# A change to a kernel

A Trainium2 kernel in Tile. Each change is traced through the code before it is run; then its result is given, and at the end why.

## The inputs

From the reference program:

~~~python
D_MODEL = 1024
BATCH = 1
SEQ = 512
DEPTH = 1
CHUNK = 64
N_MEM = 256
A_HEADS = 8
A_HEAD_DIM = 64
A_WIDTH = A_HEADS * A_HEAD_DIM
DECAY_LORA = 64
AAA_LORA = 64
GATE_LORA = 128
LNX_EPS = 64e-5
B_BLOCKS = 8
B_WIDTH = 512
B_BLOCK_DIM = B_WIDTH // B_BLOCKS
B_CONV = 4
LRU_C = 8.0
X_HEADS = 4
X_HEAD_DIM = D_MODEL // X_HEADS
D_FF = 2816
FFN_CONV = 3
NORM_EPS = 1e-6
RWKV_COLS = 3 * A_WIDTH + DECAY_LORA + AAA_LORA + GATE_LORA
P_IN = RWKV_COLS + 2 * B_WIDTH + 2 * D_MODEL
kernel_name = "hybrid_rwkv7_rglru_gated_block"
~~~

The reference program's inputs, by name, type and shape:

~~~text
x: float32 [1, 512, 1024]
mem: float32 [1, 256, 1024]
norm_mix_g: float32 [1, 1024]
w_in: float32 [1, 1024, 4864]
b_in: float32 [1, 4864]
mu_shift: float32 [1, 1792]
w0: float32 [1, 512]
w_lora_up: float32 [1, 64, 512]
a0: float32 [1, 512]
a_lora_up: float32 [1, 64, 512]
g_lora_up: float32 [1, 128, 512]
k_k: float32 [1, 512]
k_a: float32 [1, 512]
r_k: float32 [1, 8, 64]
lnx_g: float32 [1, 512]
lnx_b: float32 [1, 512]
w_branch_a: float32 [1, 512, 1024]
conv_b_w: float32 [1, 4, 512]
conv_b_b: float32 [1, 512]
w_rg_a: float32 [1, 8, 64, 64]
b_rg_a: float32 [1, 512]
w_rg_x: float32 [1, 8, 64, 64]
b_rg_x: float32 [1, 512]
lru_lambda: float32 [1, 512]
w_branch_b: float32 [1, 512, 1024]
w_mix_out: float32 [1, 1024, 1024]
norm_x_g: float32 [1, 1024]
norm_mem_g: float32 [1, 1024]
w_cq: float32 [1, 1024, 1024]
w_ckv: float32 [1, 1024, 2048]
w_co: float32 [1, 1024, 1024]
norm_ffn_g: float32 [1, 1024]
w_ffn_in: float32 [1, 1024, 5632]
ffn_conv_w: float32 [1, 3, 2816]
ffn_conv_b: float32 [1, 2816]
w_ffn_out: float32 [1, 2816, 1024]
norm_final_g: float32 [1024]
~~~

## The kernel

This version passes the check below. Parts that the changes do not touch are left out, as marked.

~~~python
import math
from contextlib import ExitStack
import concourse.bass as bass
import concourse.tile as tile
from concourse import mybir
from concourse._compat import with_exitstack
F32 = mybir.dt.float32
F32R = mybir.dt.float32r
AF = mybir.ActivationFunctionType
ALU = mybir.AluOpType
AX = mybir.AxisListType
PSUM = bass.MemoryType.PSUM
DRAM = bass.MemoryType.DRAM
P = 128
T = 512
D = 1024
KB = D // P
NMEM = 256
NH = 8
HD = 64
NC = T // HD
NPAIR = NH // 2
FB = 2816 // P
C0 = math.exp(-0.5)
IN_RWKV = [12, 13, 4, 5, 0, 1, 8, 9, 6, 7, 2, 3, 10, 11]
IN_REST = [22, 23, 24, 25, 26, 27, 28, 29, 30, 31, 32, 33, 34, 35, 36, 37, 14, 15, 16, 17, 18, 19, 20, 21]
NEARLY = 3
IN_ORDER = IN_RWKV + IN_REST
PV_LAYOUT = [
# ... lines 30 to 33 left out
PV = {}
# ... lines 35 to 38 left out
NPV = _o
NCONST = 2 * P + T + P
@with_exitstack
def hybrid_block_kernel(ctx: ExitStack, tc: tile.TileContext, xT_d, mT_d, pv_d, cst_d, win_d, wk_d, wv_d,
                        lup_d, gup_d, rga_d, rgx_d, wba_d, wbb_d, wmix_d, wq_d, wo_d, wfi_d, wfo_d, out_d):
    nc = tc.nc
    V, S, PE = nc.vector, nc.scalar, nc.tensor
    wp = ctx.enter_context(tc.tile_pool(name="wp", bufs=3))
    cp = ctx.enter_context(tc.tile_pool(name="cp", bufs=1))
    big = ctx.enter_context(tc.tile_pool(name="big", bufs=1))
    pmm = ctx.enter_context(tc.tile_pool(name="pmm", bufs=3, space=PSUM))
    prg_ctx = ExitStack()
    prg = prg_ctx.enter_context(tc.tile_pool(name="prg", bufs=1, space=PSUM))
    prw_ctx = ExitStack()
    prw = prw_ctx.enter_context(tc.tile_pool(name="prw", bufs=4, space=PSUM))
    dr = ctx.enter_context(tc.tile_pool(name="dr", bufs=1, space=DRAM))
    def mm_ps(name):
        return pmm.tile([P, T], F32, tag="mm", name=name)
    def rw_ps(name, pool=None, tag="rw", **kw):
        return (pool or prw).tile([P, T], F32, tag=tag, name=name, **kw)
    pv = cp.tile([P, NPV], F32, name="pv")
    cst = cp.tile([P, NCONST], F32, name="cst")
# ... lines 61 to 63 left out
    scmask = cst[:, 2 * P + T:]
    def par(name, i, n=1):
        o = PV[name][0]
        return pv[:, o + i:o + i + n]
    def parall(name):
        o, w = PV[name]
        return pv[:, o:o + w]
    wdma = []
    def stream(dram, name, between=None, order=None):
        for g in order or range(dram.shape[0]):
            with tc.high_priority():
                raw = wp.tile([P, 1024], F32, tag="wr", name=f"{name}_r{g}", bufs=4)
                n = 1024 if between is None else 512
                for o in range(0, 1024, n):
# ... lines 78 to 81 left out
                    elif len(wdma) == 1:
                        tc.add_manual_dep(ins.ins, wdma[0].ins.name, mybir.DependencyInfo(
                            mybir.DependencyClass.NoSync, mybir.DependencyReason.DATA), reason="order of the loads")
                between = None
                wdma.append(ins)
                hi = wp.tile([P, 1024], F32R, tag="wh", name=f"{name}_h{g}")
                lo = wp.tile([P, 1024], F32R, tag="wl", name=f"{name}_l{g}")
                for o in range(0, 1024, n):
                    S.copy(hi[:, o:o + n], raw[:, o:o + n])
                    V.tensor_tensor(lo[:, o:o + n], raw[:, o:o + n], hi[:, o:o + n].bitcast(F32), ALU.subtract)
            yield hi, lo
    def stream_quarters(srcs, name):
        for g in range(0, len(srcs), 2):
            with tc.high_priority():
                raw = wp.tile([P, 1024], F32, tag="wr", name=f"{name}_r{g // 2}", bufs=4)
                for i in range(2):
                    wdma.append(nc.sync.dma_start(raw[:, i * T:(i + 1) * T], srcs[g + i]))
                hi = wp.tile([P, 1024], F32R, tag="wh", name=f"{name}_h{g // 2}")
                lo = wp.tile([P, 1024], F32R, tag="wl", name=f"{name}_l{g // 2}")
                S.copy(hi, raw)
                V.tensor_tensor(lo, raw, hi.bitcast(F32), ALU.subtract)
            for i in range(2):
                sl = slice(i * T, (i + 1) * T)
                yield hi[:, sl], lo[:, sl]
    class Units:
        def __init__(self, dram, name, order=None):
            self.dram, self.name, self.it, self.left = dram, name, None, 0
            self.order = order
        def fill(self, between=None):
            if self.it is None:
                self.it = stream(self.dram, self.name, between, self.order)
            self.hi, self.lo = next(self.it)
            self.left, self.i = 8, 0
        def next(self):
            if self.left == 0:
                self.fill()
            i = self.i
            self.i += 1
            self.left -= 1
            return self.hi[:, i * P:(i + 1) * P], self.lo[:, i * P:(i + 1) * P]
    def sum_exact(ps, blocks, src, pool, tag, name, **kw):
        hi = pool.tile(list(src.shape), F32R, tag=tag, name=f"{name}_h", **kw)
        lo = pool.tile(list(src.shape), F32R, tag=tag, name=f"{name}_l", **kw)
        S.copy(hi, src)
        V.tensor_tensor(lo, src, hi.bitcast(F32), ALU.subtract)
        PE.matmul(ps, blocks, hi, start=True, stop=False)
        PE.matmul(ps, blocks, lo, start=False, stop=True)
    def mm3(ps, lh, ll, rh, rl, start, stop, **kw):
        PE.matmul(ps, lh, rh, start=start, stop=False, **kw)
        PE.matmul(ps, lh, rl, start=False, stop=False, **kw)
        PE.matmul(ps, ll, rh, start=False, stop=stop, **kw)
    def dense(ps, units, rhs, nkb):
        for kb in range(nkb):
            wh, wl = units.next()
            rh, rl = rhs(kb)
            mm3(ps, wh, wl, rh, rl, kb == 0, kb == nkb - 1)
    class Split:
        def __init__(self, name):
            self.t = [big.tile([P, KB, T], F32R, tag=f"act16_{i}", name=f"{name}_{i}") for i in range(2)]
        def __getitem__(self, key):
            return self.t[key[1]][(key[0],) + tuple(key[2:])]
    eps = cp.tile([P, 4], F32, name="eps")
    ones = cp.tile([P, P], F32, name="ones")
    V.memset(ones, 1.0)
    bonesr = cp.tile([P, P], F32R, name="bonesr")
# ... lines 147 to 150 left out
    def ln_exp_set():
        return tc.keep_in_program_order(S.preload_act_table_set("natural_log_exp_and_others"))
    def rsqrt(out, src, scale, bias, load=True):
        if load:
            ins = ln_exp_set()
            with tc.issue_after(ins.ins):
                S.activation(out, src, AF.Ln, scale=scale, bias=bias)
                S.activation(out, out, AF.Exp, scale=-0.5)
        else:
            S.activation(out, src, AF.Ln, scale=scale, bias=bias)
            S.activation(out, out, AF.Exp, scale=-0.5)
    class Tables:
        SETS = {AF.Ln: "natural_log_exp_and_others", AF.Exp: "natural_log_exp_and_others",
                AF.Sigmoid: "sigmoid_and_others", AF.Tanh: "sigmoid_and_others",
                AF.Gelu_apprx_tanh: "gelu_apprx_tanh_and_others"}
        def __init__(self):
            self.last = self.set = None
        def queue(self, f):
            if self.last is None:
                self.last = tc.keep_in_program_order(f())
            else:
                with tc.issue_after(self.last.ins):
                    self.last = f()
        def __call__(self, out, src, func, **kw):
            if self.SETS[func] != self.set:
                self.set = self.SETS[func]
                self.queue(lambda: S.preload_act_table_set(self.set))
            self.queue(lambda: S.activation(out, src, func, **kw))
        def rsqrt(self, out, src, scale, bias):
            self(out, src, AF.Ln, scale=scale, bias=bias)
            self(out, out, AF.Exp, scale=-0.5)
    def newton(y, v, t, scale, bias):
        V.tensor_scalar(t, v, scale, bias, ALU.mult, ALU.add)
        V.tensor_tensor(t, t, y, ALU.mult)
        V.tensor_tensor(t, t, y, ALU.mult)
        V.tensor_scalar(t, t, -0.5, 1.5, ALU.mult, ALU.add)
        V.tensor_tensor(y, y, t, ALU.mult)
    def rstd_bc(out, ssq, n, pool=None, scratch=None, load=True, **kw):
        ps = rw_ps("rs_ps", pool, **kw)
        PE.matmul(ps[:, :n], ones, ssq, start=True, stop=True)
        rsqrt(out, ps[:, :n], 1.0 / D, eps[:, 0:1], load)
        if scratch is not None:
            newton(out, ps[:, :n], scratch, 1.0 / D, 1e-6)
    dK = dr.tile([KB, P, NMEM], F32, name="dK")
    dV = dr.tile([2, P, D], F32, name="dV")
    h2 = Split("hT2")
    with tc.tile_pool(name="p0", bufs=1, reuse_waits="tile") as p0:
        ln_exp_set()
        mraw = p0.tile([P, KB, NMEM], F32, name="mraw")
        xraw = p0.tile([P, KB, T], F32, name="xraw")
        def load_m(q):
            with tc.high_priority():
                tc.keep_in_program_order(
                    nc.sync.dma_start(mraw[:, 2 * q:2 * q + 2, :], mT_d[:, 2 * q:2 * q + 2, :]))
# ... lines 205 to 208 left out
        m2 = p0.tile([P, 2, KB, NMEM], F32R, name="m2")
        mss = p0.tile([P, NMEM], F32, name="mss")
        msq = [p0.tile([P, NMEM], F32, tag="msq", name=f"msq{k}", bufs=2) for k in range(KB)]
# ... lines 212 to 220 left out
        rm = p0.tile([P, NMEM], F32, name="rm")
        rmt = p0.tile([P, NMEM], F32, name="rmt")
        rstd_bc(rm, mss, NMEM, scratch=rmt)
        rmc = p0.tile([P, 2], F32, name="rmc")
# ... lines 225 to 229 left out
        for m in range(KB):
# ... lines 231 to 235 left out
            kt = p0.tile([P, NMEM], F32, tag="kt", name=f"kt{m}", bufs=4)
            V.tensor_tensor(kt, ps[:, :NMEM], rm, ALU.mult)
            nc.gpsimd.dma_start(dK[m], kt)
        xss = p0.tile([P, T], F32, name="xss")
        for k in range(KB):
            if k == 0:
                S.activation(xss, xraw[:, k, :], AF.Square)
            else:
                xsq = p0.tile([P, T], F32, tag="xsq", name=f"xsq{k}", bufs=2)
                S.activation(xsq, xraw[:, k, :], AF.Square)
                V.tensor_tensor(xss, xss, xsq, ALU.add)
        def x_norm():
            rx = p0.tile([P, T], F32, name="rx")
            rstd_bc(rx, xss, T, prg, tag="rg")
            for k in range(KB):
                hf32 = p0.tile([P, T], F32, tag="hf32", name=f"hf32_{k}", bufs=2)
                V.scalar_tensor_tensor(hf32, xraw[:, k, :], par("nmix", k), rx, ALU.mult, ALU.mult)
                S.copy(h2[:, 0, k, :], hf32)
                V.tensor_tensor(h2[:, 1, k, :], hf32, h2[:, 0, k, :].bitcast(F32), ALU.subtract)
        st = stream(wv_d, "wv")
        for hf in range(2):
# ... lines 257 to 267 left out
            for i in range(2):
                vt = p0.tile([P, T], F32, tag="vt", name=f"vt{hf}_{i}", bufs=2)
# ... lines 270 to 273 left out
        dp = cp.tile([P, 80], F32, name="dp")
# ... lines 275 to 315 left out
    dG = dr.tile([16, P, T], F32, name="dG")
    dBo = dr.tile([4, P, T], F32, name="dBo")
    dM = dr.tile([NH * NC, HD, HD], F32, name="dM")
    dZ = dr.tile([2, NH * NC, 32, 32], F32, name="dZ")
    dZt = dr.tile([NH * NC, 32, 32], F32, name="dZt")
    def quarter(m, r, c):
        return wfi_d[2 * m + r - 1, :, (c - 1) * T:c * T]
    NQ = 2
    SLOT = {"s1": 0, "s2": 1, "s4": 2, "s3": 3}
    dS = [dr.tile([NQ, P, 4, T], F32, name=f"dS{b}") for b in range(FB // NQ)]
    def w_sums():
        for b in range(FB // NQ):
            def a(r, c):
                w = wfi_d[2 * NQ * b:2 * NQ * (b + 1)].rearrange("(n r) p f -> r p n f", r=2)
                return w[r - 1, :, :, (c - 1) * T:c * T]
            def s(name):
                return dS[b][:, :, SLOT[name], :].rearrange("n p f -> p n f")
            def put(out, src, **kw):
                tc.keep_in_program_order(nc.gpsimd.dma_start(out, src, **kw))
            put(s("s1"), a(2, 1))
            put(s("s3"), a(2, 1))
            put(s("s1"), a(2, 2), accum_op=ALU.add)
            put(s("s3"), a(1, 1), accum_op=ALU.add)
            put(s("s2"), s("s1"))
            put(s("s2"), a(1, 1), accum_op=ALU.add)
            put(s("s4"), s("s2"))
            put(s("s4"), a(1, 2), accum_op=ALU.add)
    pa_ctx = ExitStack()
    pa = pa_ctx.enter_context(tc.tile_pool(name="pa", bufs=1, reuse_waits="tile"))
    BZ = pa.tile([P, NPAIR * NC, P], F32, tag="AR", name="BZ")
    KBt = big.tile([P, NPAIR, 2 * NC + 1, HD], F32, tag="x16", name="KBt")
    vT = pa.tile([P, NPAIR, T], F32, name="vT")
    AK = pa.tile([P, 2, NPAIR * NC, P], F32, tag="SC", name="AK")
    PC = pa.tile([P, NPAIR, NC], F32, name="PC")
    tp_ctx = ExitStack()
    tp = tp_ctx.enter_context(tc.tile_pool(name="tp", bufs=1, reuse_waits="tile"))
    rg = tp.tile([P, 2, 4, P], F32, name="rg")
    nc.gpsimd.memset(rg, 0.0)
    w_sums()
    for i, dd in enumerate((rga_d, rgx_d)):
        for e in range(2):
            with tc.issue_after(wdma[-1].ins):
                nc.sync.dma_start(rg[e * HD:(e + 1) * HD, i, :, e * HD:(e + 1) * HD],
                                  dd.rearrange("(b e) i j -> e i b j", e=2)[e])
    sgx = tp.tile([P, T], F32, name="sgx")
    pp_ctx = ExitStack()
    pp = pp_ctx.enter_context(tc.tile_pool(name="pp", bufs=1, reuse_waits="tile"))
    lraw = [pp.tile([P, T], F32, tag="pk", name=f"lraw{i}", bufs=2) for i in range(2)]
    lhi = pp.tile([P, 2, T], F32R, name="lhi")
    llo = pp.tile([P, T], F32R, name="llo")
    half = (slice(0, HD), slice(HD, P))
    for i in range(2):
        with tc.issue_after(wdma[-1].ins):
            nc.sync.dma_start(lraw[i], lup_d[i])
    uin = Units(win_d, "win")
    def inproj(i):
        ps = mm_ps(f"in_ps{i}")
        dense(ps, uin, lambda kb: (h2[:, 0, kb, :], h2[:, 1, kb, :]), KB)
        return ps
    def evac_shift(ps, blk, out):
        q = pp.tile([P, T], F32, tag="q", name=f"q{blk}", bufs=2)
        V.tensor_copy(q[:, 0:1], qb[:, blk:blk + 1])
        S.activation(q[:, 1:T], ps[:, 0:T - 1], AF.Identity, scale=par("mu", blk), bias=par("b_in", blk))
        V.scalar_tensor_tensor(out, ps, omu[:, blk:blk + 1], q, ALU.mult, ALU.add)
    tab = Tables()
    twpa = pp.tile([P, T], F32, tag="pr", name="twpa", bufs=2)
    evac_shift(inproj(12), 12, twpa)
    tab(twpa[0:64, :], twpa[0:64, :], AF.Tanh)
    pwa = [pp.tile([P, T], F32R, name=f"pwa{i}") for i in range(2)]
# ... lines 385 to 393 left out
    def prep(j):
        sl = slice(j * P, (j + 1) * P)
        psw, psa = rw_ps(f"psw{j}"), rw_ps(f"psa{j}")
        for i, ps in enumerate((psw, psa)):
# ... lines 398 to 400 left out
        L = pp.tile([P, T], F32, tag="L", name=f"L{j}")
        tab(L, psw, AF.Sigmoid, bias=par("w0", j))
        at = pp.tile([P, T], F32, tag="at", name=f"at{j}")
        tab(at, psa, AF.Sigmoid, bias=par("a0", j))
        V.tensor_tensor_scan(L, smask, L, 0.0, ALU.mult, ALU.add)
        Pp = pp.tile([P, NC, HD + 1], F32, tag="Pp", name=f"Pp{j}")
        V.memset(Pp[:, :, 0:1], 1.0)
        tab(Pp[:, :, 1:], L.rearrange("p (c t) -> p c t", t=HD), AF.Exp, scale=-C0)
        tab(L, L, AF.Exp, scale=C0)
        V.tensor_copy(PC[:, j, :], Pp[:, :, HD])
        return at, L, Pp
    def prep2(j, pk, pr, at, Pi, Pp):
        c3 = lambda a: a.rearrange("p (c t) -> p c t", t=HD)
        kk = pp.tile([P, T], F32, tag="kk", name=f"kk{j}")
        S.activation(kk, pk, AF.Copy, scale=par("k_k", j))
        sq = pp.tile([P, T], F32, tag="q", name=f"sq{j}", bufs=2)
        S.activation(sq, kk, AF.Square)
        ps = rw_ps(f"ss{j}")
        PE.matmul(ps, bones, sq, start=True, stop=True)
# ... lines 420 to 427 left out
        S.activation(at, at, AF.Identity, scale=par("k_a", j), bias=oka[:, j:j + 1])
# ... lines 429 to 434 left out
    def bonus(j, pk, pr):
        V.scalar_tensor_tensor(pr, pr, par("r_k", j), pk, ALU.mult, ALU.mult)
        ps = rw_ps(f"bo{j}")
        PE.matmul(ps, bones, pr, start=True, stop=True)
        V.tensor_tensor(pr, ps, vT[:, j, :], ALU.mult)
        S.activation(pr, pr, AF.Identity, bias=par("lnx_b", j))
        nc.scalar.dma_start(dBo[j], pr)
    def kb_cols(j, e, c):
        return KBt[half[e], j, 2 * c + 1 - e:2 * c + 3 - e, :].rearrange("p a t -> p (a t)")
# ... lines 444 to 459 left out
    def gate_block(b):
        ps = inproj(22 + b)
        sg = tp.tile([P, T], F32, tag="st", name=f"gs{b}", bufs=2)
        tab(sg, ps, AF.Sigmoid, bias=par("b_in", 22 + b))
        nc.scalar.dma_start(dG[b], sg)
    for jp in range(2):
        js = (2 * jp, 2 * jp + 1)
        pks, prs = {}, {}
        for j in js:
            pks[j] = pp.tile([P, T], F32, tag="pk", name=f"pk{j}", bufs=2)
            evac_shift(inproj(4 + j), 4 + j, pks[j])
        for j in js:
            prs[j] = pp.tile([P, T], F32, tag="pr", name=f"pr{j}", bufs=2)
# ... lines 473 to 485 left out
    pq = pq_ctx.enter_context(tc.tile_pool(name="pq", bufs=1, reuse_waits="tile"))
    YB = pq.tile([P, 4, T], F32, name="YB")
    with tc.tile_pool(name="pz", bufs=1, reuse_waits="tile") as pz:
        Nm = pz.tile([P, 32, 32], F32, name="Nm")
        Zt = pz.tile([P, 32, 32], F32, name="Zt")
        Zn = pz.tile([P, 32, 32], F32, name="Zn")
        zz = pz.tile([P, 31 * 31], F32, name="zz")
# ... lines 493 to 508 left out
    pz = pz_ctx.enter_context(tc.tile_pool(name="pza", bufs=1, reuse_waits="tile"))
    ZA = pz.tile([P, 2, 32, 32], F32, name="ZA")
# ... lines 511 to 517 left out
    for g in range(4):
# ... lines 519 to 525 left out
        Hs = pz.tile([P, 16, 32], F32, tag="Hs", name=f"Hs{g}", bufs=2)
# ... lines 527 to 541 left out
    pch = pch_ctx.enter_context(tc.tile_pool(name="pch", bufs=1, space=PSUM, reuse_waits="tile"))
    ch_ctx = ExitStack()
    ch = ch_ctx.enter_context(tc.tile_pool(name="ch", bufs=1, reuse_waits="tile"))
    gup = ch.tile([P, T], F32, name="gup")
# ... lines 546 to 549 left out
    def ch_ps(name, tag):
        return pch.tile([P, T], F32, tag=tag, name=name)
    def rows_v(c):
        UV = ch.tile([P, 2, NPAIR, HD], F32, tag="UV", name=f"UV{c}", bufs=2)
        ps = ch_ps(f"vr{c}", "kv")
# ... lines 555 to 563 left out
        vm = ch.tile([P, NPAIR], F32, tag="vm", name=f"vm{c}", bufs=2)
# ... lines 565 to 570 left out
    def rows_kb(c):
        KBr = ch.tile([P, 2, NPAIR, HD], F32, tag="KBr", name=f"KBr{c}", bufs=2)
        for e in range(2):
            ps = ch_ps(f"kbr{c}_{e}", ("kv", "s")[e])
            for j in range(NPAIR):
                PE.transpose(ps[:, j * HD:(j + 1) * HD], kb_cols(j, e, c), ident[half[e], half[e]])
            S.copy(KBr[:, e], j3(ps[:, 0:256]))
        return KBr
    def pc_b(c):
        return PC[:, :, c].unsqueeze(2).to_broadcast([P, NPAIR, HD])
    def chunk(c, UV, KBr, SP):
# ... lines 582 to 588 left out
        Xs = ch.tile([P, NPAIR, HD], F32, tag="Xs", name=f"Xs{c}", bufs=2)
# ... lines 590 to 615 left out
        if not last:
            nKB = rows_kb(c + 1)
            Sn = ch.tile([P, NPAIR, HD], F32, tag="Sn", name=f"Sn{c}", bufs=2)
# ... lines 619 to 625 left out
        if c < NC - 2:
            SP = ch.tile([P, NPAIR, HD], F32, tag="SP", name=f"SP{c}", bufs=2)
# ... lines 628 to 638 left out
    ya2 = pa.tile([P, 2, 4, T], F32R, tag="AR", name="ya2")
    def group_norm(hf, jp, ps, psg):
        n = T // 2
        ts = slice(hf * n, (hf + 1) * n)
        js = slice(2 * jp, 2 * jp + 2)
        nm = f"{hf}_{jp}"
        bo = ch.tile([P, 2, n], F32, tag="bo", name=f"bo{nm}", bufs=2)
        nc.scalar.dma_start(bo, dBo[js, :, ts].rearrange("j p t -> p j t"))
        y2 = ch.tile([P, 2, n], F32, tag="y2", name=f"y2{nm}", bufs=2)
# ... lines 648 to 659 left out
        V.tensor_tensor(yT[:, js, ts], y2, g3, ALU.mult)
    def split_ya(hf, jp):
        ts = slice(hf * 256, (hf + 1) * 256)
        js = slice(2 * jp, 2 * jp + 2)
        S.copy(ya2[:, 0, js, ts], yT[:, js, ts])
        V.tensor_tensor(ya2[:, 1, js, ts], yT[:, js, ts], ya2[:, 0, js, ts].bitcast(F32), ALU.subtract)
    def px_gates(b):
        ps = inproj(14 + b)
        xb = tp.tile([P, T], F32, tag="xb", name=f"xb{b}", bufs=2)
        S.activation(xb, ps, AF.Identity, scale=par("cbw", 12 + b), bias=cbias[:, b:b + 1])
# ... lines 670 to 677 left out
        ga = tp.tile([P, T], F32, tag="ga", name=f"ga{b}", bufs=2)
        gx = tp.tile([P, T], F32, tag="gx", name=f"gx{b}", bufs=2)
        tab(ga, psa, AF.Sigmoid, bias=par("b_ga", b))
        tab(gx, psx, AF.Sigmoid, bias=par("b_gx", b))
        V.tensor_tensor(xb, xb, gx, ALU.mult)
        tab(gx, ga, AF.Tanh, scale=c4[:, b:b + 1])
        return b, xb, ga, gx
    def px_scan(b, xb, ga, gx):
        tab(ga, ga, AF.Exp, scale=c8[:, b:b + 1])
        tab(gx, gx, AF.Ln, bias=eps[:, 2:3])
        tab(gx, gx, AF.Exp, scale=0.5)
        V.scalar_tensor_tensor(gx, ga, 1.0, gx, ALU.add, ALU.mult)
        V.memset(gx[:, 0:1], 1.0)
        V.tensor_tensor(xb, xb, gx, ALU.mult)
        V.tensor_tensor_scan(YB[:, b, :], ga, xb, 0.0, ALU.mult, ALU.add)
    def py_block(b):
        ps = inproj(18 + b)
        ge = tp.tile([P, T], F32, tag="st", name=f"ge{b}", bufs=2)
        with tc.high_priority():
            tab(ge, ps, AF.Gelu_apprx_tanh, bias=par("b_in", 18 + b))
            V.tensor_tensor(YB[:, b, :], YB[:, b, :], ge, ALU.mult)
# ... lines 699 to 720 left out
    yb2 = big.tile([P, 2, 4, T], F32R, tag="act16_0", name="yb2")
    mB = big.tile([P, KB, T], F32, tag="act16_1", name="mB")
# ... lines 723 to 728 left out
    for m in range(KB):
        gb = tp.tile([P, T], F32, tag="st", name=f"gb{m}", bufs=2)
# ... lines 731 to 736 left out
    mg2 = pa.tile([P, 2, KB, T], F32R, tag="SC", name="mg2")
    pm_ctx = ExitStack()
    pm = pm_ctx.enter_context(tc.tile_pool(name="pm", bufs=2, reuse_waits="tile"))
    ua = Units(wba_d, "wba")
    for m in range(KB):
        ga = pm.tile([P, T], F32, tag="ga", name=f"gta{m}")
# ... lines 743 to 749 left out
    xr = big.tile([P, KB, T], F32, tag="x16", name="xr")
    hx = Split("hx")
    ssx = cp.tile([P, T], F32, tag="ssq", name="ssx")
    def residual(ps, m, prev, ssq, hout, gname, pool, first):
        V.tensor_tensor(xr[:, m, :], ps, prev, ALU.add)
        g = par(gname, m)
        S.activation(hout[:, 0, m, :], xr[:, m, :], AF.Identity, scale=g)
        V.scalar_tensor_tensor(hout[:, 1, m, :], xr[:, m, :], g, hout[:, 0, m, :].bitcast(F32),
                               ALU.mult, ALU.subtract)
        if first:
            S.activation(ssq, xr[:, m, :], AF.Square)
        else:
            sq = pool.tile([P, T], F32, tag="rsq", name=f"rsq_{gname}{m}", bufs=2)
            S.activation(sq, xr[:, m, :], AF.Square)
            V.tensor_tensor(ssq, ssq, sq, ALU.add)
    um = Units(wmix_d, "wmix")
    for m in range(KB):
        xin = pm.tile([P, T], F32, tag="xin", name=f"xin{m}")
        nc.scalar.dma_start(xin, xT_d[:, m, :])
        ps = mm_ps(f"mix_ps{m}")
        dense(ps, um, lambda kb: (mg2[:, 0, kb, :], mg2[:, 1, kb, :]), KB)
        residual(ps, m, xin, ssx, hx, "nx", pm, m == 0)
    pm_ctx.close()
    pa_ctx.close()
    prg_ctx.close()
    pb_ctx = ExitStack()
    pb = pb_ctx.enter_context(tc.tile_pool(name="pb", bufs=1, reuse_waits="tile"))
    rxc = pb.tile([P, 4], F32, name="rxc")
    nrx = pb.tile([P, 4], F32, name="nrx")
    pat_ctx = ExitStack()
    pat = pat_ctx.enter_context(tc.tile_pool(name="pat", bufs=1, space=PSUM, reuse_waits="tile"))
    psc = rw_ps("rxc_ps", pat, "sc", bufs=2)
    for i in range(4):
        PE.matmul(psc[:, i:i + 1], ssx[:, i * P:(i + 1) * P], ones[:, 0:1], start=True, stop=True)
# ... lines 784 to 787 left out
    o2 = pb.tile([P, 2, KB, T], F32R, name="o2")
    pk_ctx = ExitStack()
    pk = pk_ctx.enter_context(tc.tile_pool(name="pk", bufs=1, reuse_waits="tile"))
    K2 = pk.tile([P, 2, KB, NMEM], F32R, name="K2")
    V2 = pk.tile([P, 2, 2, D], F32R, name="V2")
    for i in range(2):
        kv = pk.tile([P, 4, NMEM], F32, tag="kv", name=f"kvk{i}")
        ks = slice(4 * i, 4 * i + 4)
        nc.scalar.dma_start(kv, dK[ks].rearrange("m p n -> p m n"))
        S.copy(K2[:, 0, ks], kv)
        V.tensor_tensor(K2[:, 1, ks], kv, K2[:, 0, ks].bitcast(F32), ALU.subtract)
    for i in range(2):
        kv = pk.tile([P, D], F32, tag="kv", name=f"kvv{i}")
        nc.scalar.dma_start(kv, dV[i])
        S.copy(V2[:, 0, i], kv)
        V.tensor_tensor(V2[:, 1, i], kv, V2[:, 0, i].bitcast(F32), ALU.subtract)
    uq = Units(wq_d, "wq")
    def q_head(hd):
        q2 = pk.tile([P, 2, 2, T], F32R, tag="q2", name=f"q2_{hd}", bufs=2)
        for i in range(2):
            ps = mm_ps(f"q_ps{hd}_{i}")
            dense(ps, uq, lambda kb: (hx[:, 0, kb, :], hx[:, 1, kb, :]), KB)
            S.copy(q2[:, 0, i, :], ps)
            V.tensor_tensor(q2[:, 1, i, :], ps, q2[:, 0, i, :].bitcast(F32), ALU.subtract)
        return q2
    def attend(hd, q2):
        prT = pk.tile([P, 2, 2, T], F32R, tag="prT", name=f"prT{hd}", bufs=2)
        prps = [rw_ps(f"prT_ps{hd}_{i}", pat, "prT", bufs=2) for i in range(2)]
        for tt in range(4):
            sl = slice(tt * P, (tt + 1) * P)
            ps = rw_ps(f"sc_ps{hd}_{tt}", pat, "sc", bufs=2)
            for i in range(2):
                kb = 2 * hd + i
                PE.matmul(ps[:, :NMEM], q2[:, 0, i, sl], K2[:, 0, kb, :], start=(i == 0), stop=False)
                PE.matmul(ps[:, :NMEM], q2[:, 0, i, sl], K2[:, 1, kb, :], start=False, stop=False)
                PE.matmul(ps[:, :NMEM], q2[:, 1, i, sl], K2[:, 0, kb, :], start=False, stop=(i == 1))
            st = pk.tile([P, 4], F32, tag="smst", name=f"smst{hd}_{tt}", bufs=4)
            V.tensor_reduce(st[:, 0:1], ps[:, :NMEM], AX.X, ALU.max)
            V.tensor_tensor(st[:, 1:2], st[:, 0:1], nrx[:, tt:tt + 1], ALU.mult)
            ex = pk.tile([P, NMEM], F32, tag="ex", name=f"ex{hd}_{tt}", bufs=3)
# ... lines 828 to 850 left out
    H = T // 2
    pr = ctx.enter_context(tc.tile_pool(name="pr", bufs=1, side="right", reuse_waits="tile"))
    hq = [big.tile([P, 2, 2, 4, H], F32R, tag=f"act16_{i}", name=f"hq{i}") for i in range(2)]
    hop = [hq[0][:, 0], hq[0][:, 1], hq[1][:, 0], hq[1][:, 1]]
    hop += [pr.tile([P, 2, 4, H], F32R, tag=f"hr{i}", name=f"hr{i}") for i in range(3)]
    hop = dict(zip(("B11", "b1", "b2", "B22", "b3", "B21", "b4"), hop))
    ssf = cp.tile([P, T], F32, tag="ssq", name="ssf")
    def split_op(names, src, i):
        for k, n in enumerate(names):
            sl = slice(k * H, (k + 1) * H)
            S.copy(hop[n][:, 0, i, :], src[:, sl])
            V.tensor_tensor(hop[n][:, 1, i, :], src[:, sl], hop[n][:, 0, i, :].bitcast(F32), ALU.subtract)
    ph_ctx = ExitStack()
    ph = ph_ctx.enter_context(tc.tile_pool(name="ph", bufs=2, reuse_waits="tile"))
    order = [0, 4, 1, 5, 2, 6, 3, 7]
    uo = Units(wo_d, "wo", order)
    for m in order:
        ps = mm_ps(f"co_ps{m}")
        dense(ps, uo, lambda kb: (o2[:, 0, kb, :], o2[:, 1, kb, :]), KB)
        V.tensor_tensor(xr[:, m, :], ps, xr[:, m, :], ALU.add)
        h = ph.tile([P, T], F32, tag=f"h{m // 4}", name=f"h{m}")
        S.activation(h, xr[:, m, :], AF.Identity, scale=par("nffn", m))
        i = m % 4
        if m < 4:
            h1 = h
            split_op(("B11",), h, i)
            b1 = ph.tile([P, H], F32, tag="b1", name=f"b1_{i}")
            V.tensor_tensor(b1, h[:, 0:H], h[:, H:T], ALU.subtract)
            split_op(("b1",), b1, i)
        else:
            bs = ph.tile([P, 3 * H], F32, tag="bs", name=f"bs{i}")
# ... lines 882 to 885 left out
            split_op(("b2",), b2, i)
            split_op(("B21", "B22"), h, i)
            split_op(("b3", "b4"), bs[:, H:], i)
        if m == 0:
            S.activation(ssf, xr[:, m, :], AF.Square)
        else:
            sq = ph.tile([P, T], F32, tag="rsq", name=f"rsq_nffn{m}")
            S.activation(sq, xr[:, m, :], AF.Square)
            V.tensor_tensor(ssf, ssf, sq, ALU.add)
    ph_ctx.close()
    pb_ctx.close()
    pat_ctx.close()
    pc = ctx.enter_context(tc.tile_pool(name="pc", bufs=2, reuse_waits="tile"))
    pf = ctx.enter_context(tc.tile_pool(name="pf", bufs=1, space=PSUM, reuse_waits="tile"))
    rf = pc.tile([P, T], F32, name="rf", bufs=1)
    first, rest = ("A11", "s1"), ("s2", "s4", "s3", "A12", "A22")
    plan = [(0, first), (1, first), (0, rest), (1, rest)]
    for m in range(2, FB):
        plan += [(m, first), (m, rest)]
    def source(m, n):
        if n[0] == "A":
            return quarter(m, int(n[1]), int(n[2]))
        return dS[m // NQ][m % NQ, :, SLOT[n], :]
    wq = stream_quarters([source(m, n) for m, ns in plan for n in ns], "wfi")
    RHS = {"A11": "B11", "s1": "b1", "s2": "b2", "s4": "B22", "s3": "b3", "A12": "B21", "A22": "b4"}
    def product(n, out, start):
        wh, wl = next(wq)
        b = hop[RHS[n]]
        for i in range(4):
            sl = slice(i * P, (i + 1) * P)
            mm3(out, wh[:, sl], wl[:, sl], b[:, 0, i, :], b[:, 1, i, :], start and i == 0, i == 3, skip_group_check=not start)
    NEARLY_G = FB - 14
    g2, graw, st = [], {}, {}
    for m, ns in plan:
        if ns is first:
            X, YZ = mm_ps(f"fx_ps{m}"), rw_ps(f"fyz_ps{m}", pf, "fu", bufs=3)
            sn = pc.tile([P, T], F32, tag="sn", name=f"sn{m}")
            p5 = pc.tile([P, H], F32, tag="p5", name=f"p5_{m}")
            st[m] = X, YZ, sn, p5
            X = X[:, 0:H]
            product("A11", X, True)
            S.copy(sn[:, 0:H], X)
            product("s1", YZ[:, H:T], True)
            S.copy(p5, YZ[:, H:T])
            if m == 1:
                rstd_bc(rf, ssf, T, pf)
            continue
        X, YZ, sn, p5 = st.pop(m)
        X = X[:, 0:H]
        product("s2", X, False)
        S.copy(sn[:, H:T], X)
        product("s4", YZ[:, H:T], False)
        product("s3", X, False)
        V.tensor_tensor(p5, X, p5, ALU.add)
        product("A12", YZ[:, 0:H], True)
        product("A22", X, False)
        s = pc.tile([P, T], F32, tag="s", name=f"fs{m}")
        V.tensor_tensor(s, YZ, sn, ALU.add)
        V.tensor_tensor(s, s, rf, ALU.mult)
        ac = pc.tile([P, T], F32, tag="ac", name=f"fa{m}")
        S.activation(ac, s, AF.Identity, scale=par("fcw", 44 + m), bias=par("fcb", m))
        for k in range(1, 3):
            V.scalar_tensor_tensor(ac[:, k:], s[:, 0:T - k], par("fcw", 22 * (2 - k) + m), ac[:, k:],
                                   ALU.mult, ALU.add)
        S.activation(ac, ac, AF.Gelu_apprx_tanh)
        if m < NEARLY_G:
            out = s
        else:
            out = graw[m] = pc.tile([P, T], F32, name=f"graw{m}", bufs=1)
        V.scalar_tensor_tensor(out[:, 0:H], X, -1.0, ac[:, 0:H], ALU.mult, ALU.mult)
        V.scalar_tensor_tensor(out[:, H:T], p5, -1.0, ac[:, H:T], ALU.mult, ALU.mult)
        if m < NEARLY_G:
            g = pc.tile([P, 2, T], F32R, name=f"g2_{m}", bufs=1)
            S.copy(g[:, 0, :], out)
            V.tensor_tensor(g[:, 1, :], out, g[:, 0, :].bitcast(F32), ALU.subtract)
            g2.append(g)
    gl = [big.tile([P, 4, 2, T], F32R, tag=f"act16_{i}", name=f"gl{i}") for i in range(2)]
    late = [t[:, k] for t in gl for k in range(4)]
    for i in range(3):
        t = pr.tile([P, 2, 2, T], F32R, tag=f"hr{i}", name=f"gr{i}")
        late += [t[:, 0], t[:, 1]]
    for m in range(NEARLY_G, FB):
        g = late[m - NEARLY_G]
        S.copy(g[:, 0, :], graw[m])
        V.tensor_tensor(g[:, 1, :], graw[m], g[:, 0, :].bitcast(F32), ALU.subtract)
        g2.append(g)
    uf = Units(wfo_d, "wfo")
    ln_exp_set()
    sso = cp.tile([P, T], F32, tag="ssq", name="sso")
    ro = pc.tile([P, T], F32, name="ro", bufs=1)
    def ffn_out(ps, m, ts, pts):
        n = ts.stop - ts.start
        t1 = pc.tile([P, T], F32, tag="s", name=f"t1_{m}_{ts.start}")
        V.tensor_tensor(t1[:, :n], ps[:, pts], rf[:, ts], ALU.mult)
        V.tensor_tensor(xr[:, m, ts], t1[:, :n], xr[:, m, ts], ALU.add)
        sq = sso if m == 0 else pc.tile([P, T], F32, tag="ac", name=f"t2_{m}_{ts.start}")
        S.activation(sq[:, :n], xr[:, m, ts], AF.Square)
        S.activation(xr[:, m, ts], xr[:, m, ts], AF.Identity, scale=par("nfin", m))
        if 0 < m < KB - 1:
            V.tensor_tensor(sso[:, ts], sso[:, ts], sq[:, :n], ALU.add)
        return sq[:, :n]
    for m in range(KB - 1):
        ps = mm_ps(f"fo_ps{m}")
        dense(ps, uf, lambda kb: (g2[kb][:, 0, :], g2[kb][:, 1, :]), FB)
        ffn_out(ps, m, slice(0, T), slice(0, T))
    last = [uf.next() for _ in range(FB)]
    for hf in range(2):
        ts = slice(hf * 256, (hf + 1) * 256)
        ps = mm_ps(f"fol_ps{hf}")
        for kb in range(FB):
            mm3(ps[:, :256], last[kb][0], last[kb][1], g2[kb][:, 0, ts], g2[kb][:, 1, ts], kb == 0, kb == FB - 1)
        step = 128 if hf else 256
        for o in range(0, 256, step):
            ts = slice(hf * 256 + o, hf * 256 + o + step)
            sq = ffn_out(ps, KB - 1, ts, slice(o, o + step))
            pss = rw_ps(f"rs_ps{ts.start}", pf, "fu", bufs=3)
            PE.matmul(pss[:, :step], ones, sso[:, ts], start=True, stop=False)
            PE.matmul(pss[:, :step], ones, sq, start=False, stop=True)
            rsqrt(ro[:, ts], pss[:, :step], 1.0 / D, eps[:, 0:1], load=False)
            nb = 4 if hf else 2
            for m in range(0, KB, nb):
                ms = slice(m, m + nb)
                V.tensor_tensor(xr[:, ms, ts], xr[:, ms, ts],
                                ro[:, ts].unsqueeze(1).to_broadcast([P, nb, step]), ALU.mult)
                nc.sync.dma_start(out_d[:, ms, ts], xr[:, ms, ts])
def _lay(inputs):
    import numpy as np
    I = {k: np.asarray(v) for k, v in inputs.items()}
    f = np.float32
    def cols(w, kdim, order=None):
        k, m = w.shape
        u = w.reshape(k // P, P, m // P, P).transpose(2, 0, 1, 3)
        if order is not None:
            u = u[order]
        u = u.reshape(-1, 8, P, P).transpose(0, 2, 1, 3)
        return np.ascontiguousarray(u.reshape(-1, P, 1024))
    def vec(a):
        return a.reshape(-1, P).T
# ... lines 1024 to 1047 left out
    return [
# ... lines 1049 to 1053 left out
        ("lup", c(np.stack([np.tile(I[k][0], (2, 1)) for k in ("w_lora_up", "a_lora_up")]))),
# ... lines 1055 to 1060 left out
def kernel(**inputs):
# ... lines 1062 to 1066 left out
    for name, a in _lay(inputs):
        arrays[f"in_{name}"] = a
        args.append(nc.dram_tensor(f"in_{name}", a.shape, mybir.dt.from_np(a.dtype), kind="ExternalInput").ap())
    args.append(nc.dram_tensor("out", (P, KB, T), F32, kind="ExternalOutput").ap())
# ... lines 1071 to 1076 left out
~~~

## The check

Each version is built for the chip and then run in the instruction-level simulator with its race detector on. The run must end, and the outputs must be finite and agree with the reference within bounds. A version can fail by a data race, a semaphore race, a deadlock, NaN or inf, wrong values, a read of memory that it has not written, or a refusal by the build. The simulator fills memory that was never written with NaN and refuses most reads of bytes that still belong to an earlier tile. Tile gives a tile its slot at its first write; tiles of one tag take their slots in the order in which the code first writes them, while other ready work may be reordered; a deadlock over slots is found when the kernel is built. The race detector takes semaphore waits and drains, with what follows from them, as order. Queue order serves between TensorE's matmuls and transposes, except in the row-tile case below; on another engine it does not order a compute instruction's write after an earlier compute instruction's read, whatever the distance. It also counts as data races, when nothing orders them, two engines on one PSUM bank and 32-partition quadrant, reads included; two matmuls from different row tiles of one tiling mode into one bank and quadrant; and two Pool instructions in which different Q7 cores both read or both write the same 16 partitions, the cores being counted from each operand's start partition. A wait on an engine's compute instruction covers its earlier compute instructions. Most reads of SBUF or PSUM bytes last written under another tensor's name are refused, padding included.

## Change 1, to the kernel above

~~~diff
--- before.py
+++ after.py
@@ -1,5 +1,6 @@
 import math
 from contextlib import ExitStack
+from itertools import islice
 import concourse.bass as bass
 import concourse.tile as tile
 from concourse import mybir
@@ -46,7 +47,8 @@
     wp = ctx.enter_context(tc.tile_pool(name="wp", bufs=3))
     cp = ctx.enter_context(tc.tile_pool(name="cp", bufs=1))
     big = ctx.enter_context(tc.tile_pool(name="big", bufs=1))
-    pmm = ctx.enter_context(tc.tile_pool(name="pmm", bufs=3, space=PSUM))
+    pmm_ctx = ExitStack()
+    pmm = pmm_ctx.enter_context(tc.tile_pool(name="pmm", bufs=3, space=PSUM))
     prg_ctx = ExitStack()
     prg = prg_ctx.enter_context(tc.tile_pool(name="prg", bufs=1, space=PSUM))
     prw_ctx = ExitStack()
@@ -91,18 +93,16 @@
                     V.tensor_tensor(lo[:, o:o + n], raw[:, o:o + n], hi[:, o:o + n].bitcast(F32), ALU.subtract)
             yield hi, lo
     def stream_quarters(srcs, name):
-        for g in range(0, len(srcs), 2):
+        for g, src in enumerate(srcs):
             with tc.high_priority():
-                raw = wp.tile([P, 1024], F32, tag="wr", name=f"{name}_r{g // 2}", bufs=4)
-                for i in range(2):
-                    wdma.append(nc.sync.dma_start(raw[:, i * T:(i + 1) * T], srcs[g + i]))
-                hi = wp.tile([P, 1024], F32R, tag="wh", name=f"{name}_h{g // 2}")
-                lo = wp.tile([P, 1024], F32R, tag="wl", name=f"{name}_l{g // 2}")
+                raw = wp.tile([P, 2, T], F32, tag="wr", name=f"{name}_r{g}", bufs=4)
+                wdma.append(nc.sync.dma_start(raw, src))
+                hi = wp.tile([P, 2, T], F32R, tag="wh", name=f"{name}_h{g}")
+                lo = wp.tile([P, 2, T], F32R, tag="wl", name=f"{name}_l{g}")
                 S.copy(hi, raw)
                 V.tensor_tensor(lo, raw, hi.bitcast(F32), ALU.subtract)
             for i in range(2):
-                sl = slice(i * T, (i + 1) * T)
-                yield hi[:, sl], lo[:, sl]
+                yield hi[:, i], lo[:, i]
     class Units:
         def __init__(self, dram, name, order=None):
             self.dram, self.name, self.it, self.left = dram, name, None, 0
@@ -127,14 +127,22 @@
         PE.matmul(ps, blocks, hi, start=True, stop=False)
         PE.matmul(ps, blocks, lo, start=False, stop=True)
     def mm3(ps, lh, ll, rh, rl, start, stop, **kw):
-        PE.matmul(ps, lh, rh, start=start, stop=False, **kw)
+        first = PE.matmul(ps, lh, rh, start=start, stop=False, **kw)
         PE.matmul(ps, lh, rl, start=False, stop=False, **kw)
         PE.matmul(ps, ll, rh, start=False, stop=stop, **kw)
-    def dense(ps, units, rhs, nkb):
+        return first
+    sums = iter(())
+    def sum_behind(ins, n=1):
+        for put in islice(sums, n):
+            tc.add_manual_dep(tc.keep_in_program_order(put()).ins, ins.ins.name, mybir.DependencyInfo(
+                mybir.DependencyClass.Sync, mybir.DependencyReason.DATA), reason="pace of the sums")
+    def dense(ps, units, rhs, nkb, nsum=0):
         for kb in range(nkb):
             wh, wl = units.next()
             rh, rl = rhs(kb)
-            mm3(ps, wh, wl, rh, rl, kb == 0, kb == nkb - 1)
+            ins = mm3(ps, wh, wl, rh, rl, kb == 0, kb == nkb - 1)
+            if nsum and kb % (nkb // nsum) == 0:
+                sum_behind(ins)
     class Split:
         def __init__(self, name):
             self.t = [big.tile([P, KB, T], F32R, tag=f"act16_{i}", name=f"{name}_{i}") for i in range(2)]
@@ -318,28 +326,32 @@
     dM = dr.tile([NH * NC, HD, HD], F32, name="dM")
     dZ = dr.tile([2, NH * NC, 32, 32], F32, name="dZ")
     dZt = dr.tile([NH * NC, 32, 32], F32, name="dZt")
-    def quarter(m, r, c):
-        return wfi_d[2 * m + r - 1, :, (c - 1) * T:c * T]
+    def quarter(m, r, c, n):
+        w = wfi_d[2 * m:2 * (m + n)].rearrange("(n r) p f -> r p n f", r=2)
+        return w[r - 1, :, :, (c - 1) * T:c * T]
     NQ = 2
     SLOT = {"s1": 0, "s2": 1, "s4": 2, "s3": 3}
     dS = [dr.tile([NQ, P, 4, T], F32, name=f"dS{b}") for b in range(FB // NQ)]
     def w_sums():
-        for b in range(FB // NQ):
-            def a(r, c):
-                w = wfi_d[2 * NQ * b:2 * NQ * (b + 1)].rearrange("(n r) p f -> r p n f", r=2)
-                return w[r - 1, :, :, (c - 1) * T:c * T]
+        def put(b, out, src, acc=True):
             def s(name):
                 return dS[b][:, :, SLOT[name], :].rearrange("n p f -> p n f")
-            def put(out, src, **kw):
-                tc.keep_in_program_order(nc.gpsimd.dma_start(out, src, **kw))
-            put(s("s1"), a(2, 1))
-            put(s("s3"), a(2, 1))
-            put(s("s1"), a(2, 2), accum_op=ALU.add)
-            put(s("s3"), a(1, 1), accum_op=ALU.add)
-            put(s("s2"), s("s1"))
-            put(s("s2"), a(1, 1), accum_op=ALU.add)
-            put(s("s4"), s("s2"))
-            put(s("s4"), a(1, 2), accum_op=ALU.add)
+            if type(src) is tuple:
+                src = quarter(b * NQ, *src, n=NQ)
+            else:
+                src = s(src)
+            kw = dict(accum_op=ALU.add) if acc else {}
+            return lambda: nc.gpsimd.dma_start(s(out), src, **kw)
+        nb = FB // NQ
+        for b in range(nb + 1):
+            for k in range(4):
+                if b < nb:
+                    yield (put(b, "s1", (2, 1), False), put(b, "s1", (2, 2)),
+                           put(b, "s3", (2, 1), False), put(b, "s3", (1, 1)))[k]
+                if b and k < 2:
+                    yield (put(b - 1, "s4", "s2", False), put(b - 1, "s4", (1, 2)))[k]
+                elif b < nb and k > 1:
+                    yield (put(b, "s2", "s1", False), put(b, "s2", (1, 1)))[k - 2]
     pa_ctx = ExitStack()
     pa = pa_ctx.enter_context(tc.tile_pool(name="pa", bufs=1, reuse_waits="tile"))
     BZ = pa.tile([P, NPAIR * NC, P], F32, tag="AR", name="BZ")
@@ -351,7 +363,7 @@
     tp = tp_ctx.enter_context(tc.tile_pool(name="tp", bufs=1, reuse_waits="tile"))
     rg = tp.tile([P, 2, 4, P], F32, name="rg")
     nc.gpsimd.memset(rg, 0.0)
-    w_sums()
+    sums = w_sums()
     for i, dd in enumerate((rga_d, rgx_d)):
         for e in range(2):
             with tc.issue_after(wdma[-1].ins):
@@ -368,9 +380,9 @@
         with tc.issue_after(wdma[-1].ins):
             nc.sync.dma_start(lraw[i], lup_d[i])
     uin = Units(win_d, "win")
-    def inproj(i):
+    def inproj(i, nsum=1):
         ps = mm_ps(f"in_ps{i}")
-        dense(ps, uin, lambda kb: (h2[:, 0, kb, :], h2[:, 1, kb, :]), KB)
+        dense(ps, uin, lambda kb: (h2[:, 0, kb, :], h2[:, 1, kb, :]), KB, nsum)
         return ps
     def evac_shift(ps, blk, out):
         q = pp.tile([P, T], F32, tag="q", name=f"q{blk}", bufs=2)
@@ -767,7 +779,7 @@
         xin = pm.tile([P, T], F32, tag="xin", name=f"xin{m}")
         nc.scalar.dma_start(xin, xT_d[:, m, :])
         ps = mm_ps(f"mix_ps{m}")
-        dense(ps, um, lambda kb: (mg2[:, 0, kb, :], mg2[:, 1, kb, :]), KB)
+        dense(ps, um, lambda kb: (mg2[:, 0, kb, :], mg2[:, 1, kb, :]), KB, 1)
         residual(ps, m, xin, ssx, hx, "nx", pm, m == 0)
     pm_ctx.close()
     pa_ctx.close()
@@ -806,7 +818,7 @@
         q2 = pk.tile([P, 2, 2, T], F32R, tag="q2", name=f"q2_{hd}", bufs=2)
         for i in range(2):
             ps = mm_ps(f"q_ps{hd}_{i}")
-            dense(ps, uq, lambda kb: (hx[:, 0, kb, :], hx[:, 1, kb, :]), KB)
+            dense(ps, uq, lambda kb: (hx[:, 0, kb, :], hx[:, 1, kb, :]), KB, 2)
             S.copy(q2[:, 0, i, :], ps)
             V.tensor_tensor(q2[:, 1, i, :], ps, q2[:, 0, i, :].bitcast(F32), ALU.subtract)
         return q2
@@ -866,7 +878,7 @@
     uo = Units(wo_d, "wo", order)
     for m in order:
         ps = mm_ps(f"co_ps{m}")
-        dense(ps, uo, lambda kb: (o2[:, 0, kb, :], o2[:, 1, kb, :]), KB)
+        dense(ps, uo, lambda kb: (o2[:, 0, kb, :], o2[:, 1, kb, :]), KB, 1)
         V.tensor_tensor(xr[:, m, :], ps, xr[:, m, :], ALU.add)
         h = ph.tile([P, T], F32, tag=f"h{m // 4}", name=f"h{m}")
         S.activation(h, xr[:, m, :], AF.Identity, scale=par("nffn", m))
@@ -895,70 +907,74 @@
     ph_ctx.close()
     pb_ctx.close()
     pat_ctx.close()
+    pmm_ctx.close()
     pc = ctx.enter_context(tc.tile_pool(name="pc", bufs=2, reuse_waits="tile"))
     pf = ctx.enter_context(tc.tile_pool(name="pf", bufs=1, space=PSUM, reuse_waits="tile"))
     rf = pc.tile([P, T], F32, name="rf", bufs=1)
-    first, rest = ("A11", "s1"), ("s2", "s4", "s3", "A12", "A22")
-    plan = [(0, first), (1, first), (0, rest), (1, rest)]
-    for m in range(2, FB):
-        plan += [(m, first), (m, rest)]
+    RHS = {"A11": "B11", "s1": "b1", "s2": "b2", "s4": "B22", "s3": "b3", "A12": "B21", "A22": "b4"}
     def source(m, n):
         if n[0] == "A":
-            return quarter(m, int(n[1]), int(n[2]))
-        return dS[m // NQ][m % NQ, :, SLOT[n], :]
-    wq = stream_quarters([source(m, n) for m, ns in plan for n in ns], "wfi")
-    RHS = {"A11": "B11", "s1": "b1", "s2": "b2", "s4": "B22", "s3": "b3", "A12": "B21", "A22": "b4"}
+            return quarter(m, int(n[1]), int(n[2]), NQ)
+        return dS[m // NQ][:, :, SLOT[n], :].rearrange("n p f -> p n f")
+    wq = stream_quarters([source(m, n) for m in range(0, FB, NQ) for n in RHS], "wfi")
     def product(n, out, start):
         wh, wl = next(wq)
         b = hop[RHS[n]]
         for i in range(4):
             sl = slice(i * P, (i + 1) * P)
-            mm3(out, wh[:, sl], wl[:, sl], b[:, 0, i, :], b[:, 1, i, :], start and i == 0, i == 3, skip_group_check=not start)
+            ins = mm3(out, wh[:, sl], wl[:, sl], b[:, 0, i, :], b[:, 1, i, :], start and i == 0, i == 3,
+                      skip_group_check=not start)
+            if n in ("A11", "s4") and i == 0:
+                sum_behind(ins)
     NEARLY_G = FB - 14
-    g2, graw, st = [], {}, {}
-    for m, ns in plan:
-        if ns is first:
-            X, YZ = mm_ps(f"fx_ps{m}"), rw_ps(f"fyz_ps{m}", pf, "fu", bufs=3)
-            sn = pc.tile([P, T], F32, tag="sn", name=f"sn{m}")
-            p5 = pc.tile([P, H], F32, tag="p5", name=f"p5_{m}")
-            st[m] = X, YZ, sn, p5
-            X = X[:, 0:H]
-            product("A11", X, True)
-            S.copy(sn[:, 0:H], X)
-            product("s1", YZ[:, H:T], True)
-            S.copy(p5, YZ[:, H:T])
-            if m == 1:
-                rstd_bc(rf, ssf, T, pf)
-            continue
-        X, YZ, sn, p5 = st.pop(m)
-        X = X[:, 0:H]
-        product("s2", X, False)
-        S.copy(sn[:, H:T], X)
-        product("s4", YZ[:, H:T], False)
-        product("s3", X, False)
-        V.tensor_tensor(p5, X, p5, ALU.add)
-        product("A12", YZ[:, 0:H], True)
-        product("A22", X, False)
-        s = pc.tile([P, T], F32, tag="s", name=f"fs{m}")
-        V.tensor_tensor(s, YZ, sn, ALU.add)
-        V.tensor_tensor(s, s, rf, ALU.mult)
-        ac = pc.tile([P, T], F32, tag="ac", name=f"fa{m}")
-        S.activation(ac, s, AF.Identity, scale=par("fcw", 44 + m), bias=par("fcb", m))
-        for k in range(1, 3):
-            V.scalar_tensor_tensor(ac[:, k:], s[:, 0:T - k], par("fcw", 22 * (2 - k) + m), ac[:, k:],
-                                   ALU.mult, ALU.add)
-        S.activation(ac, ac, AF.Gelu_apprx_tanh)
-        if m < NEARLY_G:
-            out = s
-        else:
-            out = graw[m] = pc.tile([P, T], F32, name=f"graw{m}", bufs=1)
-        V.scalar_tensor_tensor(out[:, 0:H], X, -1.0, ac[:, 0:H], ALU.mult, ALU.mult)
-        V.scalar_tensor_tensor(out[:, H:T], p5, -1.0, ac[:, H:T], ALU.mult, ALU.mult)
-        if m < NEARLY_G:
-            g = pc.tile([P, 2, T], F32R, name=f"g2_{m}", bufs=1)
-            S.copy(g[:, 0, :], out)
-            V.tensor_tensor(g[:, 1, :], out, g[:, 0, :].bitcast(F32), ALU.subtract)
-            g2.append(g)
+    g2, graw = [], {}
+    for m0 in range(0, FB, NQ):
+        ms = range(m0, m0 + NQ)
+        X = {m: pf.tile([P, T], F32, tag="x", name=f"fx_ps{m}", bufs=4)[:, 0:H] for m in ms}
+        YZ = {m: pf.tile([P, T], F32, tag="yz", name=f"fyz_ps{m}", bufs=4) for m in ms}
+        sn = {m: pc.tile([P, T], F32, tag="sn", name=f"sn{m}", bufs=3) for m in ms}
+        p5 = {m: pc.tile([P, H], F32, tag="p5", name=f"p5_{m}", bufs=3) for m in ms}
+        for m in ms:
+            product("A11", X[m], True)
+            S.copy(sn[m][:, 0:H], X[m])
+        for m in ms:
+            product("s1", YZ[m][:, H:T], True)
+            S.copy(p5[m], YZ[m][:, H:T])
+        if m0 == 0:
+            rstd_bc(rf, ssf, T, pf, tag="yz", bufs=4)
+        for m in ms:
+            product("s2", X[m], False)
+            S.copy(sn[m][:, H:T], X[m])
+        for m in ms:
+            product("s4", YZ[m][:, H:T], False)
+        for m in ms:
+            product("s3", X[m], False)
+            V.tensor_tensor(p5[m], X[m], p5[m], ALU.add)
+        for m in ms:
+            product("A12", YZ[m][:, 0:H], True)
+        for m in ms:
+            product("A22", X[m], False)
+        for m in ms:
+            s = pc.tile([P, T], F32, tag="s", name=f"fs{m}")
+            V.tensor_tensor(s, YZ[m], sn[m], ALU.add)
+            V.tensor_tensor(s, s, rf, ALU.mult)
+            ac = pc.tile([P, T], F32, tag="ac", name=f"fa{m}")
+            S.activation(ac, s, AF.Identity, scale=par("fcw", 44 + m), bias=par("fcb", m))
+            for k in range(1, 3):
+                V.scalar_tensor_tensor(ac[:, k:], s[:, 0:T - k], par("fcw", 22 * (2 - k) + m), ac[:, k:],
+                                       ALU.mult, ALU.add)
+            S.activation(ac, ac, AF.Gelu_apprx_tanh)
+            if m < NEARLY_G:
+                out = s
+            else:
+                out = graw[m] = pc.tile([P, T], F32, name=f"graw{m}", bufs=1)
+            V.scalar_tensor_tensor(out[:, 0:H], X[m], -1.0, ac[:, 0:H], ALU.mult, ALU.mult)
+            V.scalar_tensor_tensor(out[:, H:T], p5[m], -1.0, ac[:, H:T], ALU.mult, ALU.mult)
+            if m < NEARLY_G:
+                g = pc.tile([P, 2, T], F32R, name=f"g2_{m}", bufs=1)
+                S.copy(g[:, 0, :], out)
+                V.tensor_tensor(g[:, 1, :], out, g[:, 0, :].bitcast(F32), ALU.subtract)
+                g2.append(g)
     gl = [big.tile([P, 4, 2, T], F32R, tag=f"act16_{i}", name=f"gl{i}") for i in range(2)]
     late = [t[:, k] for t in gl for k in range(4)]
     for i in range(3):
@@ -985,20 +1001,20 @@
             V.tensor_tensor(sso[:, ts], sso[:, ts], sq[:, :n], ALU.add)
         return sq[:, :n]
     for m in range(KB - 1):
-        ps = mm_ps(f"fo_ps{m}")
+        ps = pf.tile([P, T], F32, tag="x", name=f"fo_ps{m}", bufs=4)
         dense(ps, uf, lambda kb: (g2[kb][:, 0, :], g2[kb][:, 1, :]), FB)
         ffn_out(ps, m, slice(0, T), slice(0, T))
     last = [uf.next() for _ in range(FB)]
     for hf in range(2):
         ts = slice(hf * 256, (hf + 1) * 256)
-        ps = mm_ps(f"fol_ps{hf}")
+        ps = pf.tile([P, T], F32, tag="x", name=f"fol_ps{hf}", bufs=4)
         for kb in range(FB):
             mm3(ps[:, :256], last[kb][0], last[kb][1], g2[kb][:, 0, ts], g2[kb][:, 1, ts], kb == 0, kb == FB - 1)
         step = 128 if hf else 256
         for o in range(0, 256, step):
             ts = slice(hf * 256 + o, hf * 256 + o + step)
             sq = ffn_out(ps, KB - 1, ts, slice(o, o + step))
-            pss = rw_ps(f"rs_ps{ts.start}", pf, "fu", bufs=3)
+            pss = rw_ps(f"rs_ps{ts.start}", pf, "yz", bufs=4)
             PE.matmul(pss[:, :step], ones, sso[:, ts], start=True, stop=False)
             PE.matmul(pss[:, :step], ones, sq, start=False, stop=True)
             rsqrt(ro[:, ts], pss[:, :step], 1.0 / D, eps[:, 0:1], load=False)
~~~

### Trace

**Step 1, inventory in diff order.**
- Import of `islice`. `pmm` (3 PSUM banks) moves to its own `pmm_ctx`.
- `stream_quarters`: one load per source, tiles `[P, 2, T]` on tags `wr`/`wh`/`wl`, two yields each.
- `mm3` returns its first matmul. New `sums`, `sum_behind`, and `nsum` in `dense`.
- `quarter` takes a count. `w_sums` becomes a generator of DMA closures on `dS`.
- `sums = w_sums()` replaces the call. `nsum` is 1 in `inproj`, 1 in mix, 2 in `q_head`, 1 in co.
- `pmm_ctx.close()` comes before `pf`.
- The FFN loop runs two m at a time, with `pf` tags `x` (4) and `yz` (4), and `sn`, `p5` at `bufs=3`. `fo_ps`, `fol_ps` and `pss` move to those tags.

**Step 2, does the generator make all the sums in a legal order?** `nb = 11`. At b=0, k=0..3 each yield one of the s1/s3 puts, and k=2,3 add the s2 puts: 6 items, indices 0 to 5. Each b=1..10 yields 4 + 2 + 2 = 8. At b=11 the s4 pair of batch 10 comes: 2. The total is 6 + 80 + 2 = 88, the old 11 × 8. Batch b≥1 starts at 6 + 8(b−1) in the order s1 copy, s4(b−1) copy, s1 add, s4(b−1) add, s3 copy, s2 copy, s3 add, s2 add. The s2 copy (offset 5) follows the s1 add (offset 2). The s4(b−1) copy follows the previous batch's last item, the s2 add. The additions equal the old ones: s1=A21+A22, s3=A21+A11, s2=s1+A11, s4=s2+A12. Building all four `put` values in a tuple issues nothing, since each returns a lambda, and `b`, `out`, `kw` are the parameters or locals of that `put` call, so late binding changes nothing.

**Step 3, is every sum issued before its load is traced?** A load traced before its put would read unwritten DRAM.
- `IN_ORDER` has 14 + 24 = 38 blocks, each through `inproj` with `nsum=1`; `kb % 8 == 0` holds once: 38. Some of these calls are in left-out lines.
- Mix adds 8: 46. `q_head` adds 4 × 2 × 2 = 16 (kb 0 and 4): 62. Co adds 8: 70.
- Each FFN group adds two at A11 and two at s4. Group 0 ends at 74, group 3 at 86, and A11 of group 4 finishes 88.

Loads come from a generator and are traced only at `next(wq)`. Group 0 needs up to index 9 (s4(0) add) and has 72. Group 8 needs 73 for s4(8), which is issued by the s4 products of group 0. Group 10 needs 87, issued in group 4. Every put precedes its reader by a wide margin, which a small difference in the hidden calls would not spend.

**Step 4, could the paced DMAs deadlock?** The existing call `tc.add_manual_dep(ins.ins, wdma[0].ins.name, ...)` makes the later load depend on the earlier, so the new call makes the put wait for its matmul; the class is `Sync`, so there is a real wait. The matmul is traced earlier and never needs that put. FFN matmuls need loads of `dS`, but by Step 3 those puts hang on matmuls of earlier stages or much earlier groups. The Pool queue stalls behind a put until its matmul ends; any hidden Pool work queued behind it is not a prerequisite of that earlier-traced matmul. No cycle appears.

**Step 5, are the accumulating DMAs ordered?** The Trainium skill's DMA page says an accumulate reads its destination and writes it later, and that neither queue nor engine orders dependent DMAs; a completion semaphore does. `keep_in_program_order` alone would therefore not suffice. The copy, add and read of each `dS[b]` touch the same Tile-tracked DRAM tile, though, so the RAW and WAW waits are generated. The loads of `dS` on the sync queue receive the same waits.

**Step 6, do loads and products line up?** Sources run for m0, then n in `RHS`: A11, s1, s2, s4, s3, A12, A22. Each yields m0 and then m0+1. The body calls the products in that sequence with `for m in ms`, so 14 yields match 14 products. `quarter(0,1,1,2)` takes `wfi_d[0:4]`, gives `[P,2,512]`, and its entry n is row 2(m0+n), as before. The `dS` view is also `[P,2,512]`. `hi[:, i]` is `[P,512]`, and `wh[:, sl]` is 128 contiguous columns. The slot size stays 4 KiB.

**Step 7, PSUM space.** `pf` now wants 4 + 4 = 8 banks, all of PSUM, one fp32 `[P,512]` per bank. `prg`, `pat` and `pmm` have printed closes. Are `prw` and `pch` shut too? Their closes are left out, but before this point `pmm` 3 and `pat` at least 4 (`sc` 2, `prT` 2) were live together. `prw` with 4 or `pch` with at least two tags would have exceeded 8, so both were already closed. Other-space pools are still open when `pmm` closes, but the old sequence already closes `prg` with `dr` open. Every later `mm_ps` use is replaced.

**Step 8, accumulation bits.** A11 starts X's bank; s2, s3 and A22 accumulate on the same 256 columns. s1 starts YZ on H:T and s4 accumulates there. A12 then starts on 0:H, and the skill's PSUM page says that clears bits over the whole bank, not the data. Is anything added to H:T afterwards? No: s4 for both m is done before the A12 loop. The read of all YZ covers both halves, written. `rs_ps` is a separate `yz` bank. The copies of X and YZ and the next accumulations on those banks are separated by Tile's same-bank dependencies.

**Step 9, rotation and first writes.** X 0..3 fill four slots; X4 needs X0 released, after group 0's tail. `yz` is written as YZ0, YZ1, rs_ps, YZ2; YZ3 waits for an older release. `sn` 0,1,2 take three slots, and sn3 waits for sn0's last read in `V.tensor_tensor(s, YZ[m], sn[m], ALU.add)` of group 0, which needs nothing from group 1. `p5` likewise waits for group 0's final product. Both halves of `sn` are written before that read, and `rf` is written in group 0 before its tail.

**Step 10, SBUF.** Growth is 2 + 1 = 3 KiB. Visible KiB: `wp` 40, `big` 49, `pr` 24, `pc` 2+6+3+4+4+32+28+2 = 81; together 194. Visible `cp` tiles are `cst` 3.5, `ssq` 2, `ones` and `bonesr` 1, `dp` 0.3, the small `eps`, plus `pv`, whose width is left out; with its named parameters around 1 KiB, the sum is near 202 of about 208. The left-out width of `pv` prevents an exact total, and no overflow is shown.

**Step 11, remaining places.** `rstd_bc(..., pf, tag="yz", bufs=4)` passes its keywords through to `rw_ps`. `product` exhausts `sums` harmlessly. `dense` with `nsum=0` short-circuits before the division. `pss` and `fo_ps` use declared tags with equal `bufs`.

**Step 12, weighing.** No fault was followed to a failure. The riskiest new access is the load of `dS[...]` relative to sums now spread across the kernel; the 88-item count and `if n in ("A11", "s4") and i == 0:` close it, finishing all sums in group 4. Residual doubts are the SBUF margin and the hidden `inproj` calls. The forecast is a pass.

Verdict before the run: it passes the check (chance of passing: 83 in 100).

### Result

The version passed the check.

## Why change 1 passed

A near version produced NaN or inf:

~~~text
NonfiniteError: dS10_720 has 131072 nan elements, 100%
~~~

From that version to this one:

~~~diff
--- before.py
+++ after.py
@@ -1,4 +1,5 @@
 import math
 from contextlib import ExitStack
+from itertools import islice
 import concourse.bass as bass
 import concourse.tile as tile
@@ -133,5 +134,5 @@
     sums = iter(())
     def sum_behind(ins, n=1):
-        for put in (p for p, _ in zip(sums, range(n))):
+        for put in islice(sums, n):
             tc.add_manual_dep(tc.keep_in_program_order(put()).ins, ins.ins.name, mybir.DependencyInfo(
                 mybir.DependencyClass.Sync, mybir.DependencyReason.DATA), reason="pace of the sums")
~~~

The easiest thing to break is that all 88 closures of `w_sums` must be issued. The line that keeps this right is `for put in islice(sums, n):`, which with n = 1 takes one item and issues it. The rule is Python's, so it comes from the code.

The near version's `zip(sums, range(n))` pulls an item from `sums` before it finds `range(n)` spent. Each call therefore issues one put and discards the next.

Items 0, 2, 4, … stay. In batch 0 that drops the s1 add, the s2 copy and the s2 add. In every later batch it drops the s4 copy and add of the batch before, and its own s2 copy and add. No s2 slot is ever written.

Item 86 is the `s4` copy of batch 10, reading `s("s2")`. It is even, so it stays, at the 44th call, before the FFN loads. Its source view holds 128 × 2 × 512 = 131072 elements, all unwritten. That fits the message's `dS10_720 has 131072 nan elements, 100%`, likely from this copy; the message does not name the instruction. It is also the only `s4` copy that survives.

On a chip. No chip run of this version is shown, and a pass in the simulator leaves that open.

The trace in hindsight. The forecast was right. Step 3 decided it: 38 + 8 + 16 + 8 = 70 calls before the FFN, then four per group, so item 87 goes out at A11 of group 4. Recounted, this holds, as do 6 + 80 + 2 = 88 and item 73 for s4(8).

The count takes one item per call without testing `islice` against over-consumption, which is exactly where the near version broke.

Step 3 rested on left-out `inproj` calls, step 7 on left-out pool closes, and step 10 guessed `pv` at about 1 KiB. The pass settles the space doubt and that every sum is issued before its load.

To carry over. When a change paces work by drawing items from a shared generator, check how many items each call consumes as well as how many it issues: `zip` with the generator first discards one when the other iterator ends.
